# A change to a kernel

A Trainium2 kernel in raw Bass. Each change is traced through the code before it is run; then its result is given, and at the end why.

## The inputs

From the reference program:

~~~python
D_MODEL = 1024
BATCH = 1
SEQ = 1024
DEPTH = 1
CHUNK = 64
GMLP_BLOCK = 128
GMLP_WIDTH = D_MODEL
GMLP_GROUPS = 8
GMLP_GROUP_DIM = GMLP_WIDTH // GMLP_GROUPS
CONV_WIDTH = D_MODEL
CONV_K = 3
PEER_HEADS = 8
PEER_KEY_DIM = 256
PEER_HALF = PEER_KEY_DIM // 2
PEER_N_KEYS = 128
PEER_N_EXPERTS = PEER_N_KEYS * PEER_N_KEYS
PEER_TOPK = 16
PEER_TOKEN_BLOCK = 128
IN_COLS = 2 * GMLP_WIDTH + 3 * CONV_WIDTH + 2 * D_MODEL
DEEPNORM_ALPHA = (2.0 * DEPTH) ** 0.25
DEEPNORM_BETA = (8.0 * DEPTH) ** -0.25
LN_EPS = 1e-5
kernel_name = "hybrid_gmlp_shortconv_peer_deepnorm_adaln"
_drawn_inputs = setup_inputs
def setup_inputs(seed: int = 0) -> dict:
    key = jax.random.key(seed)
    ks = jax.random.split(key, 24)
    nrm = lambda k, shape, s: jax.random.normal(k, shape, jnp.float32) * s
    L, D = DEPTH, D_MODEL
    gate_bias = jnp.concatenate([jnp.zeros((2 * D,)), jnp.ones((D,))] * 2)
    return {
        "x": nrm(ks[0], (BATCH, SEQ, D), 1.0),
        "c": nrm(ks[1], (BATCH, D), 1.0),
        "w_cond": nrm(ks[2], (L, D, 6 * D), 0.5 * D ** -0.5),
        "b_cond": gate_bias[None] + nrm(ks[3], (L, 6 * D), 0.02),
        "w_in": nrm(ks[4], (L, D, IN_COLS), D ** -0.5),
        "gmlp_ln_g": 1.0 + nrm(ks[5], (L, GMLP_WIDTH), 0.05),
        "gmlp_ln_b": nrm(ks[6], (L, GMLP_WIDTH), 0.02),
        "w_spatial": nrm(ks[7], (L, GMLP_GROUPS, GMLP_BLOCK, GMLP_BLOCK), GMLP_BLOCK ** -0.5),
        "b_spatial": 1.0 + nrm(ks[8], (L, GMLP_GROUPS, GMLP_BLOCK), 0.1),
        "conv_w": nrm(ks[9], (L, CONV_K, CONV_WIDTH), CONV_K ** -0.5),
        "p_a": nrm(ks[10], (L, GMLP_WIDTH, D), DEEPNORM_BETA * GMLP_WIDTH ** -0.5),
        "p_b": nrm(ks[11], (L, CONV_WIDTH, D), DEEPNORM_BETA * CONV_WIDTH ** -0.5),
        "w_o": nrm(ks[12], (L, D, D), DEEPNORM_BETA * D ** -0.5),
        "ln1_g": 1.0 + nrm(ks[13], (L, D), 0.05),
        "ln1_b": nrm(ks[14], (L, D), 0.02),
        "w_q_peer": nrm(ks[15], (L, D, PEER_HEADS * PEER_KEY_DIM), D ** -0.5),
        "sub_keys": nrm(ks[16], (L, PEER_HEADS, 2, PEER_N_KEYS, PEER_HALF), PEER_HALF ** -0.5),
        "expert_u": nrm(ks[17], (L, PEER_N_EXPERTS, D), D ** -0.5),
        "expert_v": nrm(ks[18], (L, PEER_N_EXPERTS, D), DEEPNORM_BETA),
        "ln2_g": 1.0 + nrm(ks[19], (L, D), 0.05),
        "ln2_b": nrm(ks[20], (L, D), 0.02),
    }
def setup_inputs(seed=0):
    import zlib
    import numpy as np
    out = dict(_drawn_inputs(seed))
    spreads = {}
    factors = {'gmlp_ln_b': 4.299, 'ln2_b': 2.951}
    for name, (base, spread) in spreads.items():
        noise = np.random.default_rng([zlib.crc32(name.encode()), seed]).standard_normal(out[name].shape)
        drawn = base * np.exp(spread * noise) if base else spread * noise
        out[name] = __import__('jax').numpy.asarray(drawn.astype(out[name].dtype))
    for name, factor in factors.items():
        out[name] = (out[name] * factor).astype(out[name].dtype)
    return out
~~~

## The kernel

This version passes the check below. Parts that the changes do not touch are left out, as marked.

~~~python
from contextlib import ExitStack
import numpy as np
import concourse.bass as bass
from concourse import mybir
ALU = mybir.AluOpType
ACT = mybir.ActivationFunctionType
F32 = mybir.dt.float32
F16 = mybir.dt.float16
U32 = mybir.dt.uint32
I32 = mybir.dt.int32
AX_X = mybir.AxisListType.X
P = 128
D = 1024
# ... lines 14 to 16 left out
HEADS = 8
NKEYS = 128
TOPK = 16
# ... lines 20 to 29 left out
NBLK = {"A": 3, "B": 5}
# ... lines 31 to 34 left out
SB = NBLK["A"]
NT = NTOK["B"]
HB = NT // 2
NGRP = 32
# ... lines 39 to 41 left out
def _order():
# ... lines 43 to 45 left out
    for h in range(HEADS):
        order.append(("A", "Q", h))
        for _ in range(1 + h % 2):
# ... lines 49 to 53 left out
    for h in range(2, HEADS):
        order += [("B", "E", e + i) for i in range(5)] + [("B", "Q", h)]
        e += 5
    order += [("B", "E", i) for i in range(e, 2 * NGRP)]
# ... lines 58 to 60 left out
N_OF = {u: n for n, u in enumerate(UNITS)}
CONVERTED = [x == "A" or kind in "EW" for x, kind, _ in UNITS]
V_OF = [sum(CONVERTED[:n]) for n in range(len(UNITS))]
N_FRONT_CONV = sum(COUNT.values())
# ... lines 65 to 109 left out
X_MOD = X_MIX_A + 2 * SB
X_HB = X_MOD + 1
X_H2A = X_HB + 2 * KD
X_QA = X_H2A + KD
X_MIX_B = X_QA + HEADS * QT["A"]
X_H2B = X_MIX_B + 2 * DB
X_QB = X_H2B + 2 * KD
X_IDX = X_QB + HEADS * QT["B"]
X_G = X_IDX + 6
X_END = X_G + NT // 4
def _h_set(x, first_x, first_h, shift):
    return {"x": x, "shift": shift, "x0": first_x, "h0": first_h,
            "tiles": [(k, lo, hi) for lo, hi in SPLIT[x] for k in range(KD)]}
H_SET = {"HA": _h_set("A", X_HA, 0, 0), "HB": _h_set("B", X_HB, KD, 0), "H2A": _h_set("A", X_H2A, 3 * KD, 2),
         "H2B": _h_set("B", X_H2B, 4 * KD, 2)}
X_MIX = {"A": X_MIX_A, "B": X_MIX_B}
X_Q = {"A": X_QA, "B": X_QB}
N_SPREAD = NT // 32
E_SPREAD = 2 * NGRP - N_SPREAD - 4
SLOTS = SB * HEADS * TOPK
LAG = 24
def _sections():
    k = {("B", "U", u): 0 for u in (1, 2, 3)}
    for u in range(16):
        k["B", "M", u] = 3
    for u in range(4):
        k["B", "O", u] = 1
# ... lines 137 to 143 stand in the diff
        k["B", "W", 2 * g] = left * (g + 1) // groups - left * g // groups
    return k
SECTION = _sections()
SEC_UNITS = [u for u in UNITS if u in SECTION]
SEC_OF = {u: c for c, u in enumerate(SEC_UNITS)}
_AT = [sum(SECTION[u] for u in SEC_UNITS[:c]) for c in range(len(SEC_UNITS) + 1)]
SEC_V = [range(_AT[c], _AT[c + 1]) for c in range(len(SEC_UNITS))]
_DOTTED = [0, LAG // 3, 2 * LAG // 3] + [min(SLOTS, at + LAG) for at in _AT[3:]]
SEC_U = [range(_DOTTED[c], _DOTTED[c + 1]) for c in range(len(SEC_UNITS))]
def _rows():
    rows = []
    for c in range(len(SEC_UNITS)):
        rows += [("u", s, c) for s in SEC_U[c]] + [("v", s, c) for s in SEC_V[c]]
# ... lines 157 to 162 stand in the diff
    _, kind, u = unit
    if kind in "UM":
        return "front"
    if kind == "W":
        return "out"
    if kind == "E" and u >= E_SPREAD:
        return "spread"
    return "rank" if kind == "E" and u < E_SPREAD - 3 else "own"
def _places():
    last, seen, places, at = {}, {}, [], 0
    for m, (_, _, c) in enumerate(ROWS):
        ring = BUFFERS[_buffers_of(SEC_UNITS[c])]
        r = min(ring, key=lambda i: last.get(i, -1))
        places.append((r, last.get(r), seen.get(r, 0)))
        last[r], seen[r] = m, seen.get(r, 0) + 1
# ... lines 178 to 185 stand in the diff
OUT_N = len(OUT_ORDER)
LAST_SHARED = [t for t in OUT_LAST if t in SHARED]
SHARED_POS = [OUT_ORDER.index(t) for t in SHARED]
def trunk_layer(nc, x, c_row, w_cond, b_col, w_front, ln_g, ln_b, w_spat, b_spat, conv_w,
                ln1_g, ln1_b, keys_t, u_units, v_units, u_rows, v_rows, ln2_g, ln2_b, out):
    with ExitStack() as ctx:
        def sb(name, shape, dt=F32):
            return ctx.enter_context(nc.sbuf_tensor(name, shape, dt))
        def sem(name):
            return ctx.enter_context(nc.semaphore(name))
        def v3(ap, a):
            return ap.rearrange("p (a b) -> p a b", a=a)
        w = sb("w", [P, NW, 2, 2048], F16)
        stage = sb("stage", [P, 2, 2048])
        rows = sb("rows", [P, 4, D])
        h2_sp = sb("h2_sp", [P, SB, D])
        acc_sp = sb("acc_sp", [P, SB, D])
        hB = sb("hB", [P, 2, KD, NT], F16)
        R1 = sb("R1", [P, 5120])
        Z = sb("Z", [P, 5120 + 5120 + 3844 + 3072 + 1024])
        ident = sb("ident", [P, P])
        iota_i = sb("iota_i", [P, P], I32)
        iota_jk = sb("iota_jk", [P, TOPK, TOPK], F16)
        cw = sb("cw", [P, KD, 3])
        bcol = sb("bcol", [P, 48])
# ... lines 211 to 220 left out
        weight_sp = sb("weight_sp", [P, SLOTS])
        gate_sp = sb("gate_sp", [P, SLOTS])
        idx_sp = sb("idx_sp", [P, SLOTS], U32)
# ... lines 224 to 228 left out
        acc_flat = acc_sp[:, :, :].rearrange("p a d -> p (a d)")
# ... lines 230 to 233 left out
        xt = {"A": acc_sp[:, :, :], "B": v3(R1[:, :], DB)}
        x2 = {"A": v3(rows_flat[:, 0:3072], SB), "B": v3(zone(R2, 5120), DB)}
# ... lines 236 to 290 left out
        rk = {"A": rank_views(SB, rows_flat, acc_flat, zone(R3 + 3072, 2048)),
              "B": rank_views(DB, zone(R2, 6400), zone(R2 + 6400, 4880), zone(R2 + 11280, 2048))}
        def by_slot(ap):
            return ap.rearrange("p (h k b) -> p b h k", h=HEADS, b=SB)
        idx_f = idx_sp[:, :].bitcast(F32)
        i1_all = {"A": by_slot(weight_sp[:, :]), "B": by_head(zone(R2 + 13328, 640), DB)}
        i2_all = {"A": by_slot(idx_f), "B": by_head(zone(R2 + 13968, 640), DB)}
        s_all = {"A": by_slot(gate_sp[:, :]), "B": by_head(zone(R2 + 14608, 640), DB)}
        row_at = [rows[:, i, :] for i in range(4)]
        row_at += [stage[:, i // 2, 1024 * (i % 2):1024 * (i % 2 + 1)] for i in range(4)]
        row_at += [zone(15248 + 1024 * i, 1024) for i in range(2)]
        row_at += [zone(12288 + 1024 * i, 1024) for i in range(2)]
        row_at += [R1[:, 1024 * i:1024 * (i + 1)] for i in range(5)]
# ... lines 304 to 331 left out
        x_in = {"A": sem("xA_in"), "B": sem("xB_in")}
        x2_in = {"A": sem("x2A_in"), "B": sem("x2B_in")}
# ... lines 334 to 344 left out
        x1_stored = {"A": sem("x1A_stored"), "B": sem("x1B_stored")}
# ... lines 346 to 349 left out
        row_in = [sem(f"row_in{i}") for i in range(17)]
# ... lines 351 to 354 left out
        ident_ready = sem("ident_ready")
        mask_ready = sem("mask_ready")
        tanh_c = sem("tanh_c")
        cond_used = sem("cond_used")
        mod_ready = sem("mod_ready")
        var_ready = sem("var_ready")
        std_ready = sem("std_ready")
        norm_ready = sem("norm_ready")
        th_ready = sem("th_ready")
        h_split = sem("h_split")
        hi_done = sem("hi_done")
        lo_done = sem("lo_done")
        tile_ready = sem("tile_ready")
        tile_free = sem("tile_free")
        x_ready = sem("x_ready")
        x_free = [sem(f"x_free{i}") for i in range(4)]
        evA_free = sem("evA_free")
        evB_free = sem("evB_free")
        evC_free = sem("evC_free")
        x1_ready = sem("x1_ready")
        sc_ready = sem("sc_ready")
        sc_used = sem("sc_used")
        s_shift = sem("s_shift")
        s_exp = sem("s_exp")
        gate_ready = sem("gate_ready")
        slots_ready = sem("slots_ready")
# ... lines 381 to 386 stand in the diff
        oh_ready = sem("oh_ready")
        prod_ready = sem("prod_ready")
        c_hi_ready = sem("c_hi_ready")
        c_ready = sem("c_ready")
        v_ready = sem("v_ready")
        v_free = sem("v_free")
        y_ready = sem("y_ready")
        dve_step = sem("dve_step")
        block = ctx.enter_context(nc.Block())
        def wait(eng, s, value):
            if value > 0:
                eng.wait_ge(s, value)
        def wait_x(eng, a):
            eng.wait_ge(x_ready, a + 1)
        V_LAST = {x: T_OF[N_OF[x, "V", 3]] + NBLK[x] for x in "AB"}
        O_LAST = {"A": T_OF[N_OF["A", "O", 3]] + SB, "B": T_O + 4 * DB}
        M_LAST = {x: done_tile(N_OF[x, "M", 15]) for x in "AB"}
        Q_LAST = {x: done_tile(N_OF[x, "Q", 7]) for x in "AB"}
        E_LAST = done_tile(N_OF["B", "E", 2 * NGRP - 1])
        R_XA, R_XB, R_VA, R_OA, R_HA, R_VB = range(6)
        R_OB = 6
        R_END = R_OB + 2 * DB
        EVA, EVB, EVC = {"A": 0, "B": 10}, {"A": 0, "B": 18}, {"A": 0, "B": 8}
        @block.sync
        def _(sp):
            def store_hl(n):
                sp.wait_ge(lo_done, V_OF[n] + 1)
                f = FRONT[UNITS[n][1]] + UNITS[n][2]
                sp.dma_start(hl_dram[f], w[:, n % NW]).then_inc(hl_stored[n % NW], 16)
            stored = [0]
            def store_to(v):
                while stored[0] <= min(v, N_FRONT_CONV - 1):
                    store_hl(CONV_N[stored[0]])
                    stored[0] += 1
            def load(n):
                x, kind, u = UNITS[n]
                if CONVERTED[n]:
                    v = V_OF[n]
                    store_to(v - 2)
# ... lines 426 to 432 stand in the diff
                f = FRONT[kind] + u
                m = N_OF["A", kind, u]
                if CONVERTED[n - NW]:
                    store_to(V_OF[n - NW])
                sp.wait_ge(hl_stored[m % NW], 16 * STORES[m])
                wait(sp, hl_stored[n % NW], 16 * stored_before(n))
                sp.wait_ge(tile_ready, done_tile(n - NW))
                sp.dma_start(w[:, n % NW], hl_dram[f]).then_inc(w_in[n % NW], 16)
            def cond_pair(i):
                wait(sp, cond_used, i - 3)
                sp.dma_start(cond_ring[i % 4], w_cond[2 * i:2 * i + 2].rearrange("c p k -> p c k")).then_inc(cond_in[i % 4], 16)
            sp.dma_start(c_bc, c_row.partition_broadcast(P)).then_inc(c_in, 16)
            sp.dma_start(bcol[:, :], b_col).then_inc(small_in, 16)
            sp.dma_start(xt["A"], x[0:NTOK["A"]].rearrange("(b p) d -> p b d", p=P)).then_inc(x_in["A"], 16)
            for i in range(8):
                cond_pair(i)
                if i == 5:
                    load(0)
            load(1)
            sp.dma_start(cw[:, :, :], conv_w).then_inc(small_in, 16)
            load(2)
            load(3)
            sp.dma_start(par[:, 0, :], ln_g.partition_broadcast(P)).then_inc(ln_in, 16)
            sp.dma_start(par[:, 1, :], ln_b.partition_broadcast(P)).then_inc(ln_in, 16)
            sp.dma_start(bs_b.rearrange("p g i -> p (g i)"), b_spat.partition_broadcast(P)).then_inc(bs_in, 16)
# ... lines 458 to 467 left out
            sp.wait_ge(tile_ready, M_LAST["A"])
# ... lines 469 to 471 left out
            sp.wait_ge(x_ready, X_MIX_A + 2 * SB)
# ... lines 473 to 481 left out
            sp.dma_start(x1_dram[0:SB].rearrange("b p d -> p b d"), xt["A"]).then_inc(x1_stored["A"], 16)
# ... lines 483 to 500 left out
            sp.wait_ge(tile_ready, M_LAST["B"])
            sp.dma_start(x2["B"], x[NTOK["A"]:S].rearrange("(b p) d -> p b d", p=P)).then_inc(x2_in["B"], 16)
            for b in range(DB):
                sp.wait_ge(x1_ready, 2 + b)
                sp.dma_start(x1_dram[SB + b], xt["B"][:, b, :]).then_inc(x1_stored["B"], 16)
# ... lines 506 to 515 left out
            for b in range(2):
                sp.wait_ge(g_stored[b], 16 * N_SPREAD // 2)
# ... lines 518 to 524 left out
                    load(first_w + 2 * (g + 2) + 1)
                if g + 2 < NGRP:
                    load_group(g + 2)
            sp.wait_ge(x1_stored["A"], 16)
            sp.wait_ge(x1_stored["B"], 16 * DB)
            sp.wait_ge(c_ready, NGRP)
            for b in range(NB):
                sp.dma_start(x_end[b], x1_dram[b]).then_inc(x_end_in, 16)
            sp.dma_start(par_end[:, 0, :], mod_row[5 * D:6 * D].partition_broadcast(P)).then_inc(end_in, 16)
            sp.dma_start(par_end[:, 1, :], ln2_g.partition_broadcast(P)).then_inc(end_in, 16)
            sp.dma_start(par_end[:, 2, :], ln2_b.partition_broadcast(P)).then_inc(end_in, 16)
            for b in range(NB):
                sp.wait_ge(y_ready, b + 1)
                sp.dma_start(out[b * P:(b + 1) * P, :], x_end[b]).then_inc(out_stored, 16)
            sp.wait_ge(out_stored, 16 * NB)
        @block.gpsimd
        def _(pool):
            pool.memset(ident[:, :], 0.0).then_inc(zeroed, 1)
            pool.wait_ge(zeroed, 1)
            pool.affine_select(out=ident[:, :], in_=ident[:, :], compare_op=ALU.not_equal, fill=1.0, base=0,
                               pattern=[[-1, P]], channel_multiplier=1).then_inc(ident_ready, 1)
            pool.iota(iota_i[:, :], pattern=[[1, P]], base=0, channel_multiplier=0).then_inc(ident_ready, 1)
            for i in range(2):
                pool.wait_ge(ws_in, 16 * (i + 1))
                pool.memset(ws_t[64:P, :, 0:64], 0.0).then_inc(mask_ready, 1)
            pool.wait_ge(mask_ready, 2)
# ... lines 551 to 558 stand in the diff
                    if PHASE[m] == "spread":
                        pool.wait_ge(oh_keys_ready, 1)
                    if PHASE[m] == "out":
# ... lines 562 to 571 stand in the diff
                return nc.scalar.activation(dst, src, func, scale=scale)
            def make_hi(n):
                if n >= len(UNITS) or not CONVERTED[n]:
                    return
                v = V_OF[n]
                act.wait_ge(stage_in[v % 2], 16 * (v // 2 + 1))
                if n - NW in STORES:
                    act.wait_ge(hl_stored[n % NW], 16 * STORES[n - NW])
                activation(w[:, n % NW, 0, :], stage[:, v % 2, :], ACT.Copy, WS).then_inc(hi_done, 1)
            def evacuate(t, dst, func=ACT.Copy, scale=DESCALE):
                act.wait_ge(tile_ready, t + 1)
                src = psU[t % 4][:, 0:dst.free_size()] if False else psU[t % 4]
                n = 1
                for d in dst.shape[1:]:
                    n *= d
                activation(dst, src[:, 0:n], func, scale).then_inc(tile_free, 1)
            def feature(n, dst, func=ACT.Copy, scale=DESCALE):
                x, t = UNITS[n][0], T_OF[n]
                for j in range(2):
                    if x == "A":
                        evacuate(t + j, dst[:, j, :], func, scale)
                    else:
                        for half in range(2):
                            evacuate(t + 2 * j + half, dst[:, j, half * HB:(half + 1) * HB], func, scale)
            def root(k, at):
                act.wait_ge(var_ready, k + 1)
                nc.scalar.activation(std[:, at], vare[:, at], ACT.Sqrt).then_inc(std_ready, 1)
            def h_hi_tiles(name, lo, hi):
                h = H_SET[name]
                for i in range(lo, hi):
                    k, first, last = h["tiles"][i]
                    a, n = h["x0"] + i, (last - first) * P
                    act.wait_ge(x_free[a % 4], a // 4 + 1)
                    activation(h_hi[h["x"]][:, k, first * P:last * P], ring[name][:, (h["h0"] + i) % 4, 0:n]
                               ).then_inc(th_ready, 1)
# ... lines 607 to 613 stand in the diff
                if h >= 2:
                    act.wait_ge(sc_used, (HEADS if x == "B" else 0) + h - 1)
                flat = rk[x]["sc"][h % 2].rearrange("p b h k -> p (b h k)")
                for i in range(QT[x]):
                    a = X_Q[x] + QT[x] * h + i
                    n = min(HT, 256 * NBLK[x] - HT * i)
                    wait_x(act, a)
                    activation(flat[:, HT * i:HT * i + n], psX[a % 4][:, 0:n]).then_inc(x_free[a % 4], 1)
            def section_gelu(n):
                if UNITS[n][:2] == ("B", "O") or UNITS[n] == ("B", "Q", 0):
                    return
                if n and UNITS[n - 1] in SEC_OF:
                    gelu_dots(SEC_OF[UNITS[n - 1]])
            act.wait_ge(c_in, 16)
            nc.scalar.activation(c_th, c_bc, ACT.Tanh, scale=0.5).then_inc(tanh_c, 1)
            root(R_XA, slice(0, SB))
            make_hi(0)
            make_hi(1)
            h_hi_tiles("HA", 0, KD)
            make_hi(2)
            make_hi(3)
            for n, (x, kind, u) in enumerate(UNITS):
                if kind == "W":
                    break
                t = T_OF[n]
                if (x, kind, u) in H_AT:
                    h_hi_tiles(*H_AT[x, kind, u])
                if kind == "V":
                    for b in range(NBLK[x]):
                        evacuate(t + b, xt[x][:, b, u * UC:(u + 1) * UC], ACT.Gelu_apprx_tanh)
                        if x == "B" and u == 0 and b == 1:
                            root(R_OA, slice(0, SB))
                        if x == "B" and u == 1 and b == 0:
                            root(R_HA, slice(0, SB))
# ... lines 648 to 673 left out
                elif kind == "O" and x == "A":
                    for b in range(SB):
                        evacuate(t + b, xt[x][:, b, u * UC:(u + 1) * UC])
                elif kind == "O":
                    if u == 0:
                        for b in range(DB):
                            for c in range(4):
                                evacuate(T_O + 4 * b + c, xt[x][:, b, c * UC:(c + 1) * UC])
                            if b:
                                root(R_OB + 2 * (b - 1), slice(SB + b - 1, SB + b))
                                root(R_OB + 2 * (b - 1) + 1, slice(SB + b - 1, SB + b))
                            before = ("B", "O", b - 2) if b >= 2 else ("B", "M", 15)
                            if b != 1:
                                gelu_dots(SEC_OF[before])
# ... lines 688 to 696 left out
                elif kind == "E":
# ... lines 698 to 700 left out
                    slot = v3(a_ring[:, u % 4, :], 2)
                    def spread_out(r):
                        i = u - E_SPREAD
# ... lines 704 to 710 left out
                    spreading = E_SPREAD <= u < E_SPREAD + N_SPREAD
                    if spreading and u >= E_SPREAD + 2:
                        act.wait_ge(g_stored[u % 2], 16 * ((u - E_SPREAD) // 2))
                    for j in range(2):
                        for half in range(2):
                            if spreading:
                                spread_out(2 * j + half)
                            evacuate(t + 2 * j + half, slot[:, j, half * HB:(half + 1) * HB], ACT.Gelu_apprx_tanh)
                if (x, kind, u) == ("A", "V", 1):
                    root(R_XB, slice(SB, NB))
                if n and UNITS[n - 1][1] == "Q":
                    scores(UNITS[n - 1][0], UNITS[n - 1][2])
                make_hi(n + NW)
                if (x, kind, u) == ("A", "V", 3):
                    root(R_VA, slice(0, SB))
                if (x, kind, u) == ("B", "V", 3):
                    root(R_VB, slice(SB, NB))
                if kind == "E":
                    if E_SPREAD <= u < E_SPREAD + N_SPREAD:
                        i = u - E_SPREAD
                        for a in range(X_G + 8 * i + 4, X_G + 8 * i + 8):
                            act.wait_ge(x_free[a % 4], a // 4 + 1)
                        act.dma_start(g_dram[:, :, i, :].rearrange("g p n -> p g n"),
                                      gbuf[i % 2].rearrange("p (g j) t -> p g (j t)", g=NGRP)
                                      ).then_inc(g_stored[i % 2], 16)
                    act.wait_ge(tile_free, t + 4)
                    act.dma_start(a_dram[u // 2, :, 2 * (u % 2):2 * (u % 2) + 2, :], v3(a_ring[:, u % 4, :], 2)
                                  ).then_inc(a_stored[u % 4], 16)
                if (x, kind, u) == ("B", "C", 11):
                    act.wait_ge(s_shift, 1)
                    activation(gate_sp[:, :], gate_sp[:, :], ACT.Exp).then_inc(s_exp, 1)
                if (x, kind, u) == ("B", "E", E_SPREAD - 3):
                    act.wait_ge(s_shift, 2)
                    activation(s_all["B"], s_all["B"], ACT.Exp).then_inc(s_exp, 1)
                section_gelu(n)
            def coefficients_hi(g):
                act.wait_ge(prod_ready, g + 1)
# ... lines 748 to 754 stand in the diff
            section_gelu(first_w)
            for g in range(NGRP):
                if g + 1 < NGRP:
                    coefficients_hi(g + 1)
                for half in range(2):
                    n = first_w + 2 * g + half
                    if n + NW < len(UNITS):
                        act.wait_ge(v_ready, OUT_N * g + DB * (half + 1))
                        make_hi(n + NW)
                section_gelu(first_w + 2 * g + 1)
            for b in range(NB):
                root(R_END + b, slice(b, b + 1))
        @block.vector
        def _(dve):
            V = nc.vector
            count = [0]
            def step(ins):
                count[0] += 1
                return ins.then_inc(dve_step, 1)
            def settle():
                dve.wait_ge(dve_step, count[0])
            def make_lo(n):
                if n >= len(UNITS) or not CONVERTED[n]:
                    return
                v = V_OF[n]
# ... lines 780 to 796 left out
            def aggregate(blocks, parts):
# ... lines 798 to 801 left out
                V.tensor_scalar(vare[:, at], mv[:, at, 1], EPS, None, ALU.add).then_inc(var_ready, 1)
# ... lines 803 to 806 left out
            def normalise(k, dst, src, blocks, first, done=None):
                inverse(k, blocks)
                settle()
                for b in blocks:
                    ins = V.tensor_scalar(dst[:, b - first, :], src[:, b - first, :], mv[:, b, 0:1], rstd[:, b:b + 1],
                                          ALU.subtract, ALU.mult)
                    if done is None or b != blocks[-1]:
# ... lines 814 to 816 left out
            def affine(k, dst, blocks, first, g, shift, done):
                if k is not None:
                    inverse(k, blocks)
                for b in blocks:
                    y = dst[:, b - first, :]
                    step(V.scalar_tensor_tensor(y, y, mv[:, b, 0:1], g, ALU.subtract, ALU.mult))
                settle()
                for b in blocks:
                    y = dst[:, b - first, :]
                    ins = V.scalar_tensor_tensor(y, y, rstd[:, b:b + 1], shift, ALU.mult, ALU.add)
                    if b == blocks[-1] and done is not None:
# ... lines 828 to 830 left out
            def split_h(name, lo, hi):
                h = H_SET[name]
                x, tiles, shift = h["x"], h["tiles"], h["shift"]
                for i in range(lo, hi + 2 * (hi == len(tiles))):
                    if i < len(tiles):
# ... lines 836 to 839 left out
                        V.tensor_scalar(ring[name][:, (h["h0"] + i) % 4, 0:n], psX[a % 4][:, 0:n],
                                        cols[:, shift + 1, k:k + 1], cols[:, shift, k:k + 1], ALU.mult, ALU.add
                                        ).then_inc(x_free[a % 4], 1)
                    if i >= 2:
                        k, first, last = tiles[i - 2]
                        n, at = (last - first) * P, slice(first * P, last * P)
                        dve.wait_ge(th_ready, h["h0"] + i - 1)
                        V.tensor_tensor(h_lo[x][:, k, at], ring[name][:, (h["h0"] + i - 2) % 4, 0:n], h_hi[x][:, k, at],
                                        ALU.subtract).then_inc(h_split, 1)
            def cond_dots(i):
                dve.wait_ge(cond_in[i % 4], 16 * (i // 4 + 1))
                for c in range(2):
                    wc = cond_ring[i % 4][:, c, :]
                    ins = V.scalar_tensor_tensor(wc, wc, 0.5, c_bc, ALU.mult, ALU.mult,
                                                 accum_out=modc[:, 2 * i + c:2 * i + c + 1])
                    if c:
                        ins.then_inc(cond_used, 1)
                    else:
                        step(ins)
            def columns(kind, start):
                step(V.tensor_scalar(cols[:, kind, :], modc[:, start:start + KD], AS, None, ALU.mult))
                step(V.tensor_scalar(cols[:, kind + 1, :], modc[:, start + KD:start + 2 * KD], 1.0, AS, ALU.add, ALU.mult))
                settle()
            def u_row(slot, j, c):
                r, _, uses = PLACES[ROW_OF["u", slot]]
                dve.wait_ge(row_in[r], 16 * (uses + 1))
                V.scalar_tensor_tensor(row_at[r], row_at[r], 1.0, h2_sp[:, slot % SB, :], ALU.mult, ALU.mult,
                                       accum_out=dots[:, c % 4, j:j + 1]).then_inc(row_used, 1)
            def v_row(slot):
# ... lines 869 to 875 stand in the diff
            weighed = [0]
            def weigh(c):
                at = SEC_U[c]
                if c < 0 or not at:
                    return
                weighed[0] += 1
                dve.wait_ge(gelu_ready, weighed[0])
                at = slice(at[0], at[-1] + 1)
                V.scalar_tensor_tensor(weight_sp[:, at], dots[:, c % 4, 0:at.stop - at.start], WS * AS,
                                       gate_sp[:, at], ALU.mult, ALU.mult).then_inc(weight_ready, 1)
            def section(unit):
                if unit not in SEC_OF:
                    return
                c = SEC_OF[unit]
                for j, slot in enumerate(SEC_U[c]):
                    u_row(slot, j, c)
                    yield
                if SEC_V[c]:
                    assert c >= 3 and SEC_V[c][-1] < SEC_U[c - 2].start
                    dve.wait_ge(weight_ready, weighed[0])
# ... lines 896 to 903 stand in the diff
                for _ in section(unit):
                    pass
            dve.wait_ge(ident_ready, 2)
            step(V.tensor_copy(iota_jk[:, :, :], iota_i[:, 0:TOPK].unsqueeze(2).to_broadcast([P, TOPK, TOPK])))
            step(V.memset(modc[:, :], 0.0))
            dve.wait_ge(x_in["A"], 16)
            statistics(xt["A"], blk("A"), 0)
            dve.wait_ge(tanh_c, 1)
            step(V.scalar_tensor_tensor(c_bc, c_th, 1.0, c_bc, ALU.add, ALU.mult))
            normalise(R_XA, xt["A"], xt["A"], blk("A"), 0, norm_ready)
            settle()
            for i in range(8):
                cond_dots(i)
                if i > 5:
                    make_lo(i - 6)
            dve.wait_ge(small_in, 32)
            dve.wait_ge(cond_used, 8)
            settle()
            step(V.tensor_tensor(modc[:, 0:16], modc[:, 0:16], bcol[:, 0:16], ALU.add))
            settle()
            columns(0, 0)
            split_h("HA", 0, KD)
            make_lo(2)
            V.memset(evA["A"][:, :, 0:2], 0.0).then_inc(evA_free, 1)
            make_lo(3)
            def v_statistics(x, n, u):
# ... lines 930 to 941 left out
            def conv_unit(x, n, u):
# ... lines 943 to 945 left out
                if u % 3 == 1:
# ... lines 947 to 957 left out
                    for tap in (1, 2):
                        for j in range(2):
                            ins = V.scalar_tensor_tensor(evC[x][:, j, :], e[:, j, tap:tap + tok], cw[:, 2 * q + j, tap:tap + 1],
                                                         evC[x][:, j, :], ALU.mult, ALU.add)
# ... lines 962 to 972 left out
            def mix_out(x):
                for i in range(2 * NBLK[x]):
# ... lines 975 to 977 left out
                    ins = V.tensor_tensor(mixb[x][:, g:g + 4, b * P:(b + 1) * P],
                                          psX[a % 4][:, :].rearrange("p (g i) -> p g i", g=4),
                                          bs_b[:, g:g + 4, :], ALU.add)
# ... lines 981 to 993 left out
            def merge_unit(x, n, u):
# ... lines 995 to 998 left out
                if u % 4 == 1:
                    V.scalar_tensor_tensor(evAd[x], evB[x], 1.0, evAd[x], ALU.add, ALU.mult).then_inc(evB_free, 1)
                    return
                V.scalar_tensor_tensor(evC[x], evB[x], 1.0, evC[x], ALU.add, ALU.mult).then_inc(evB_free, 1)
                dve.wait_ge(evB_free, EVB[x] + 10 + 2 * q + 2)
                V.tensor_tensor(evAd[x], evAd[x], evC[x], ALU.add).then_inc(evC_free, 1)
# ... lines 1005 to 1009 left out
            def o_unit_A(n, u):
# ... lines 1011 to 1016 left out
                step(V.tensor_tensor(y, y, row(par[:, 0, at], SB), ALU.mult))
                settle()
                step(V.scalar_tensor_tensor(y, x2["A"][:, :, at], ALPHA, y, ALU.mult, ALU.add))
                settle()
                for b in range(SB):
                    step(V.bn_stats(stats[:, b, u, :], xt["A"][:, b, at]))
                settle()
            def after_o_A():
# ... lines 1025 to 1030 left out
                step(V.tensor_scalar(par[:, 1, :], par[:, 1, :], 1.0, None, ALU.add))
                settle()
                step(V.tensor_tensor(h2_sp[:, :, :], x2["A"], row(par[:, 1, :], SB), ALU.mult))
                settle()
                V.tensor_tensor(h2_sp[:, :, :], h2_sp[:, :, :], row(par[:, 0, :], SB), ALU.add).then_inc(h2_ready, 1)
            def o_block_B(b):
# ... lines 1037 to 1041 left out
                blocks = range(SB + b, SB + b + 1)
                step(V.tensor_tensor(y, y, par[:, 0, :], ALU.mult))
                settle()
                step(V.scalar_tensor_tensor(y, xb, ALPHA, y, ALU.mult, ALU.add))
                settle()
                statistics(xt["B"], blocks, SB)
                affine(R_OB + 2 * b, xt["B"], blocks, SB, par[:, 1, :], par[:, 2, :], x1_ready)
                dve.wait_ge(x1_ready, 2 + b)
                statistics(xt["B"], blocks, SB)
                normalise(R_OB + 2 * b + 1, x2["B"], xt["B"], blocks, SB, norm_ready)
# ... lines 1052 to 1072 left out
            def rank(x, h):
# ... lines 1074 to 1082 left out
                yield
                best16_second(items)
                V.tensor_copy(k["idx16"], idx).then_inc(sc_used, 1)
                for first, rows_, columns in ((0, slice(0, 4), slice(0, TOPK)), (64, slice(4, TOPK), slice(0, 4))):
                    n, m = rows_.stop - rows_.start, columns.stop
                    dst = cand[:, :, first:first + n * m].rearrange("p b (i j) -> p b i j", i=n)
                    step(V.tensor_tensor(dst, vals[:, :, 0, rows_].unsqueeze(3).to_broadcast([P, nb, n, m]),
                                         vals[:, :, 1, columns].unsqueeze(2).to_broadcast([P, nb, n, m]), ALU.add))
                settle()
                yield
                items = [(tops[:, b, :], sel[:, b, :], cand[:, b, :], k["cand2"][:, b, :]) for b in range(nb)]
                best16_first(items)
                yield
                best16_second(items)
                def slot(dst):
                    return dst[:, :, h, :]
                step(V.tensor_copy(slot(s_all[x]), tops))
# ... lines 1100 to 1107 left out
                step(V.scalar_tensor_tensor(k["at_f"], k["sel_bf"], -12.0, k["sel_af"], ALU.add, ALU.max))
                settle()
                step(V.tensor_scalar(k["off_f"], k["at_f"], 4.0, 48.0, ALU.mult, ALU.add))
# ... lines 1111 to 1117 left out
                for half, dst in ((0, i1_all[x]), (1, i2_all[x])):
                    yield
# ... lines 1120 to 1126 left out
                    for n in (8, 4, 2):
                        step(V.tensor_tensor(cmp_t[:, :, 0:n, :], cmp_t[:, :, 0:n, :], cmp_t[:, :, n:2 * n, :], ALU.add))
                        settle()
                    step(V.tensor_tensor(slot(dst), cmp_t[:, :, 0, :], cmp_t[:, :, 1, :], ALU.add))
# ... lines 1131 to 1138 left out
            def gates(x, done):
# ... lines 1140 to 1142 left out
                step(V.tensor_reduce(total, s4, AX_X, ALU.add))
# ... lines 1144 to 1149 left out
            def slots_A():
                step(V.scalar_tensor_tensor(idx_f, weight_sp[:, :], float(NKEYS), idx_f, ALU.mult, ALU.add))
# ... lines 1152 to 1154 left out
            def rank_some(x, h, pieces):
                if (x, h) not in ranks:
                    ranks[x, h] = rank(x, h)
                for _ in range(pieces):
# ... lines 1159 to 1189 left out
            def spreads(unit):
                return unit[1] == "E" and unit[2] >= E_SPREAD - 1
            n_pairs = 24
            pair = 8
            for n, unit in enumerate(UNITS):
# ... lines 1195 to 1197 left out
                if x == "A" and kind != "Q" and n % 2 == 0 and n >= 2 and pair < n_pairs:
                    cond_dots(pair)
                    pair += 1
                    if pair == n_pairs:
                        dve.wait_ge(cond_used, n_pairs)
                        settle()
                        V.tensor_tensor(modc[:, 16:48], modc[:, 16:48], bcol[:, 16:48], ALU.add).then_inc(mod_ready, 1)
# ... lines 1205 to 1211 left out
                if x == "B" and kind == "C" and 1 <= u <= DB:
                    after_v("B", R_VB, range(SB + u - 1, SB + u))
                if kind == "V":
                    if (x, u) == ("A", 1):
                        dve.wait_ge(x_in["B"], 16)
                        statistics(xt["B"], blk("B"), SB)
                    if (x, u) == ("A", 2):
                        normalise(R_XB, xt["B"], xt["B"], blk("B"), SB, norm_ready)
# ... lines 1220 to 1256 left out
                if kind == "E" and u < E_SPREAD - 4:
# ... lines 1258 to 1264 left out
                if kind == "E" and u == E_SPREAD - 4:
                    rank_some("B", 7, 9)
                    shift_scores("B")
                if kind == "E" and u == E_SPREAD - 2:
                    gates("B", 2)
                if kind == "E" and u == E_SPREAD - 1:
                    idx_t()
                if kind == "E" and u >= E_SPREAD + N_SPREAD:
                    make_lo(n + NW - 1)
                    rows_of(unit)
                elif kind == "E" and u >= E_SPREAD:
                    rest = section(unit)
                    for q in range(8 * (u - E_SPREAD), 8 * (u - E_SPREAD) + 8):
# ... lines 1278 to 1283 left out
                    for _ in rest:
# ... lines 1285 to 1302 left out
            def shared_out(g, i):
                pos = SHARED_POS[i] if g < NGRP - 1 else OUT_LAST.index(SHARED[i])
                dve.wait_ge(v_ready, OUT_N * g + pos + 1)
                dst = acc[:, i, :]
                wait(dve, v_free, 3 * (g - 1) + i + 1)
                if g == 0:
                    V.tensor_copy(dst, ps_shared[:, :]).then_inc(v_free, 1)
                else:
                    V.tensor_tensor(dst, ps_shared[:, :], dst, ALU.add).then_inc(v_free, 1)
            product(0)
            coefficients_lo(0)
            for g in range(NGRP):
                rest = section(("B", "W", 2 * g))
                def some(k):
                    for _ in range(k):
                        next(rest, None)
                some(1)
                make_lo(first_w + 2 * g + NW - 1)
                if g + 1 < NGRP:
                    shared_out(g, 0)
                    product(g + 1)
                some(2)
                if g + 1 < NGRP:
                    shared_out(g, 1)
                    coefficients_lo(g + 1)
                make_lo(first_w + 2 * g + NW)
                some(2)
                if g + 1 < NGRP:
# ... lines 1331 to 1337 stand in the diff
                y = y_end[b % 2]
                if b < SB:
                    step(V.scalar_tensor_tensor(y, acc_sp[:, b, :], DESCALE, par_end[:, 0, :], ALU.mult, ALU.mult))
                else:
                    persistent = [t for t in OUT_ORDER if t not in SHARED]
                    for half in range(2):
                        tile = (b - SB, half)
                        at = slice(half * HT, (half + 1) * HT)
                        dve.wait_ge(v_ready, OUT_N * (NGRP - 1) + OUT_LAST.index(tile) + 1)
                        if tile in SHARED:
                            i = SHARED.index(tile)
                            shared_out(NGRP - 1, i)
                            dve.wait_ge(v_free, 3 * (NGRP - 1) + LAST_SHARED.index(tile) + 1)
                            src = acc[:, i, :]
                        else:
                            src = ps_out[persistent.index(tile)][:, :]
                        step(V.scalar_tensor_tensor(y[:, at], src, DESCALE, par_end[:, 0, at], ALU.mult, ALU.mult))
                settle()
                step(V.scalar_tensor_tensor(x_end[b], x_end[b], ALPHA, y, ALU.mult, ALU.add))
                settle()
                for half in range(2):
                    step(V.bn_stats(stats[:, b, half, :], x_end[b][:, half * HT:(half + 1) * HT]))
                settle()
                aggregate(range(b, b + 1), 2)
                inverse(R_END + b, range(b, b + 1))
                step(V.scalar_tensor_tensor(x_end[b], x_end[b], mv[:, b, 0:1], par_end[:, 1, :], ALU.subtract, ALU.mult))
                settle()
                V.scalar_tensor_tensor(x_end[b], x_end[b], rstd[:, b:b + 1], par_end[:, 2, :],
                                       ALU.mult, ALU.add).then_inc(y_ready, 1)
# ... lines 1367 to 1369 left out
        def _(pe):
# ... lines 1371 to 1374 left out
            def product(ps, lhs, rhs, chunks, start=True, stop=True, between=None):
                n = len(chunks)
                for s, k in enumerate(chunks):
# ... lines 1378 to 1390 left out
            def feature_unit(n, hl, between=None):
# ... lines 1392 to 1396 left out
                for j in range(2):
                    for i, (lo, hi) in enumerate(parts):
# ... lines 1399 to 1430 left out
            def q_scores(x, n, h):
# ... lines 1432 to 1435 left out
                for i in range(QT[x]):
                    ps = x_tile(X_Q[x] + QT[x] * h + i)
                    for m, (b, half) in enumerate(pairs[4 * i:4 * i + 4]):
# ... lines 1439 to 1445 left out
            for n, (x, kind, u) in enumerate(UNITS):
# ... lines 1447 to 1475 left out
                elif (x, kind) == ("B", "O"):
                    if u == 0:
# ... lines 1478 to 1482 left out
                        for i, (lo, hi) in enumerate(SPLIT["B"]):
# ... lines 1484 to 1489 left out
                elif kind == "E" and E_SPREAD <= u < E_SPREAD + N_SPREAD:
                    def spread(r, s):
                        if s not in (2, 6):
                            return
                        q = 8 * (u - E_SPREAD) + 2 * r + (s == 6)
# ... lines 1495 to 1506 left out
                if (x, kind, u) == ("B", "E", E_SPREAD - 2):
# ... lines 1508 to 1524 left out
            for g in range(NGRP):
                pe.wait_ge(c_ready, g + 1)
                for i, (b, half) in enumerate(OUT_ORDER if g < NGRP - 1 else OUT_LAST):
# ... lines 1528 to 1542 left out
def kernel(**inputs):
# ... lines 1544 to 1547 left out
    part = {name: w_in[4 * i:4 * i + 4] for i, name in enumerate(("u", "v", "gB", "gC", "z", "ga", "gb"))}
# ... lines 1549 to 1584 left out
~~~

## The check

Each version is built for the chip and then run in the instruction-level simulator with its race detector on. The run must end, and the outputs must be finite and agree with the reference within bounds. A version can fail by a data race, a semaphore race, a deadlock, NaN or inf, wrong values, a read of memory that it has not written, or a refusal by the build. The simulator fills memory that was never written with NaN and refuses most reads of bytes that still belong to an earlier tile.

## Change 1, to the kernel above

~~~diff
--- before.py
+++ after.py
@@ -137,7 +137,7 @@
     for h in range(HEADS):
         k["B", "Q", h] = 2
     for e in range(2 * NGRP):
-        k["B", "E", e] = 2 + e % 2 if e < E_SPREAD else 1 + e % 2 if e < E_SPREAD + N_SPREAD else 3
+        k["B", "E", e] = 2 if E_SPREAD <= e < E_SPREAD + N_SPREAD else 3
     groups = NGRP - 1
     left = SLOTS - sum(k.values())
     for g in range(groups):
@@ -157,6 +157,11 @@
     return rows
 ROWS = _rows()
 ROW_OF = {row[:2]: m for m, row in enumerate(ROWS)}
+BY_POOL = [table == "v" and slot % SB == SB - 1 for table, slot, _ in ROWS]
+POOL_USED = [sum(BY_POOL[:m + 1]) for m in range(len(ROWS))]
+ROWS_USED = [m + 1 - POOL_USED[m] for m in range(len(ROWS))]
+POOL_LEAD = 5
+WEIGHED = [sum(1 for c in range(len(SEC_U)) if SEC_U[c] and SEC_U[c][0] <= slot) for slot in range(SLOTS)]
 BUFFERS = {"front": [0, 1, 2, 3, 4, 5, 6, 7], "own": [0, 1, 2, 3], "rank": [0, 1, 2, 3, 8, 9],
            "spread": [0, 1, 2, 3, 10, 11], "out": [0, 1, 2, 3, 12, 13, 14, 15, 16]}
 def _buffers_of(unit):
@@ -178,8 +183,8 @@
     return places
 PLACES = _places()
 PHASE = [_buffers_of(SEC_UNITS[c]) for _, _, c in ROWS]
-FRONT_ROWS = max(m for m, (r, _, _) in enumerate(PLACES) if 4 <= r < 8) + 1
-SPREAD_ROWS = max(m for m, (r, _, _) in enumerate(PLACES) if r in (10, 11)) + 1
+FRONT_ROWS = max(m for m, (r, _, _) in enumerate(PLACES) if 4 <= r < 8)
+SPREAD_ROWS = max(m for m, (r, _, _) in enumerate(PLACES) if r in (10, 11))
 SHARED = ((1, 0), (4, 0), (2, 1))
 OUT_ORDER = [(b, half) for half in range(2) for b in range(DB)]
 OUT_LAST = [(b, half) for b in range(DB) for half in range(2)]
@@ -381,6 +386,7 @@
         h2_ready = sem("h2_ready")
         acc_zeroed = sem("acc_zeroed")
         row_used = sem("row_used")
+        pool_used = sem("pool_used")
         gelu_ready = sem("gelu_ready")
         weight_ready = sem("weight_ready")
         oh_keys_ready = sem("oh_keys_ready")
@@ -426,7 +432,8 @@
                     if v >= 2:
                         sp.wait_ge(lo_done, v - 1)
                     if (x, kind, u) in (("B", "E", 0), ("B", "E", 1)):
-                        sp.wait_ge(row_used, FRONT_ROWS)
+                        sp.wait_ge(row_used, ROWS_USED[FRONT_ROWS])
+                        sp.wait_ge(pool_used, POOL_USED[FRONT_ROWS])
                     src = u_units[u] if kind == "E" else v_units[u] if kind == "W" else w_front[FRONT[kind] + u]
                     sp.dma_start(stage[:, v % 2, :], src).then_inc(stage_in[v % 2], 16)
                     return
@@ -551,8 +558,24 @@
             pool.wait_ge(slots_ready, 1)
             pool.wait_ge(h2_ready, 1)
             pool.memset(acc_sp[:, :, :], 0.0).then_inc(acc_zeroed, 1)
+            def add_row(m):
+                _, slot, c = ROWS[m]
+                r, _, uses = PLACES[m]
+                pool.wait_ge(row_in[r], 16 * (uses + 1))
+                pool.wait_ge(weight_ready, WEIGHED[slot])
+                if slot >= SB:
+                    pool.wait_ge(pool_used, POOL_USED[m] - 1)
+                dst = acc_sp[:, slot % SB, :]
+                nc.gpsimd.scalar_tensor_tensor(dst, row_at[r], weight_sp[:, slot:slot + 1], dst,
+                                               ALU.mult, ALU.add).then_inc(pool_used, 1)
+            pool.wait_ge(acc_zeroed, 1)
+            added = 0
             for m, (table, slot, _) in enumerate(ROWS):
                 r, before, _ = PLACES[m]
+                while added <= m - POOL_LEAD or before is not None and added <= before:
+                    if BY_POOL[added]:
+                        add_row(added)
+                    added += 1
                 if m and PHASE[m] != PHASE[m - 1]:
                     if PHASE[m] == "rank":
                         pool.wait_ge(norm_ready, 5 + DB)
@@ -562,10 +585,15 @@
                         for i in range(4):
                             pool.wait_ge(a_stored[i], 16 * 16)
                 if before is not None:
-                    pool.wait_ge(row_used, before + 1)
+                    pool.wait_ge(row_used, ROWS_USED[before])
+                    if POOL_USED[before]:
+                        pool.wait_ge(pool_used, POOL_USED[before])
                 pool.indirect_dma_start(row_at[r], None, u_rows if table == "u" else v_rows,
                                         bass.IndirectOffsetOnAxis(ap=idx_sp[:, slot:slot + 1], axis=0)
                                         ).then_inc(row_in[r], 16)
+            for m in range(added, len(ROWS)):
+                if BY_POOL[m]:
+                    add_row(m)
         @block.scalar
         def _(act):
             def activation(dst, src, func=ACT.Copy, scale=1.0):
@@ -607,7 +635,7 @@
             def gelu_dots(c):
                 k = len(SEC_U[c])
                 if k:
-                    act.wait_ge(row_used, ROW_OF["u", SEC_U[c][-1]] + 1)
+                    act.wait_ge(row_used, ROWS_USED[ROW_OF["u", SEC_U[c][-1]]])
                     d = dots[:, c % 4, 0:k]
                     activation(d, d, ACT.Gelu_apprx_tanh).then_inc(gelu_ready, 1)
             def scores(x, h):
@@ -748,7 +776,8 @@
                 if g >= 2:
                     act.wait_ge(v_ready, OUT_N * (g - 1))
                 else:
-                    act.wait_ge(row_used, SPREAD_ROWS)
+                    act.wait_ge(row_used, ROWS_USED[SPREAD_ROWS])
+                    act.wait_ge(pool_used, POOL_USED[SPREAD_ROWS])
                 activation(c_hi[g % 2], A_t[g % 2]).then_inc(c_hi_ready, 1)
             first_w = N_OF["B", "W", 0]
             coefficients_hi(0)
@@ -869,7 +898,7 @@
                 r, _, uses = PLACES[ROW_OF["v", slot]]
                 dve.wait_ge(row_in[r], 16 * (uses + 1))
                 if slot >= SB:
-                    dve.wait_ge(row_used, ROW_OF["v", slot - SB] + 1)
+                    dve.wait_ge(row_used, ROWS_USED[ROW_OF["v", slot - SB]])
                 dst = acc_sp[:, slot % SB, :]
                 V.scalar_tensor_tensor(dst, row_at[r], weight_sp[:, slot:slot + 1], dst,
                                        ALU.mult, ALU.add).then_inc(row_used, 1)
@@ -896,8 +925,9 @@
                     if c < 4:
                         dve.wait_ge(acc_zeroed, 1)
                 for slot in SEC_V[c]:
-                    v_row(slot)
-                    yield
+                    if not BY_POOL[ROW_OF["v", slot]]:
+                        v_row(slot)
+                        yield
                 if c >= 2:
                     weigh(c - 2)
             def rows_of(unit):
@@ -1331,7 +1361,8 @@
                     shared_out(g, 2)
                 for _ in rest:
                     pass
-            dve.wait_ge(row_used, len(ROWS))
+            dve.wait_ge(row_used, ROWS_USED[-1])
+            dve.wait_ge(pool_used, POOL_USED[-1])
             dve.wait_ge(end_in, 48)
             dve.wait_ge(x_end_in, 16 * NB)
             def close(b):
~~~

### Trace

1. The hunks in diff order.
- `_sections`: B/E units get 2 v rows in the spread range and 3 elsewhere.
- New tables `BY_POOL`, `POOL_USED`, `ROWS_USED`, `POOL_LEAD`, `WEIGHED`.
- `FRONT_ROWS` and `SPREAD_ROWS` lose their `+ 1`.
- New semaphore `pool_used`.
- The sp load of E 0 and E 1 into `stage` waits on both counts.
- Pool gets `add_row`, writing `acc_sp[:, 2, :]`, with a catch-up loop, a second reuse wait and a tail.
- `gelu_dots`, `coefficients_hi` and `v_row` take new counts.
- `section` skips Pool's rows.
- The close waits on both semaphores.

2. Section counts. NT = 640, N_SPREAD = 20, E_SPREAD = 64 - 20 - 4 = 40. Rows: M 48, O 4, Q 16, E 44*3 + 20*2 = 172, total 240. `left` = 384 - 240 = 144 over 31 groups, so 4 or 5 per W section. The assertion `SEC_V[c][-1] < SEC_U[c - 2].start` for W: at + 4 against at - 10 + 24, which holds; at the cap the start is 384 and the last slot 383. For M 0 (c = 3): last slot 2 against SEC_U[1].start = 8. No u section exceeds the front's 8 columns of `dots`.

3. Count meaning. `ROWS_USED[m] = m + 1 - POOL_USED[m]` is inclusive of m and counts only Vector rows. Row 29 is v slot 2 (24 front u rows, then u 24..26 and v 0..2). `BY_POOL[29]` is true, so POOL_USED[29] = 1 and ROWS_USED[29] = 29. Vector increments `row_used` for rows 0..28, which is 29. Does dropping `+ 1` from `FRONT_ROWS` leave the wait one short? Both constants now serve only as indices into inclusive tables, so the last row is still counted.

4. Front boundary. Rows 0..119 cycle over eight buffers; row 119 is buffer 7 and v slot 47, with 47 % 3 = 2, hence Pool's. `sp.wait_ge(pool_used, POOL_USED[FRONT_ROWS])` waits for 16 adds. Could Pool withhold the sixteenth until something that needs E 0? The own ring holds 0..3: rows 120..123 have `before` 112..115, all in M 15. At m = 124 the loop runs `added <= 119` before the wait for row 120. That add needs only its own row, an old weight and Pool's preceding add, so it is reached without E 0. Both `stage` loads are then ordered after Pool's and Vector's reads.

5. Weights. `weigh(0)` runs at the end of section 2, giving count 1. WEIGHED[2] = 1, and WEIGHED[8] = 2. For an M slot in the middle, say 23 (section 10), WEIGHED is 3, and those weights were formed around section 4. For any v slot the assertion puts its u section at c - 3 or earlier, weighed by the end of section c - 1. All rows up to that point precede m, and their DMAs have been issued because Pool adds only indices below the current m. A cycle between `weight_ready` and `row_in` therefore does not form. Different columns of `weight_sp` are written while Pool reads completed ones.

6. Accumulator. Slot % 3 = 2 goes only to Pool, so its block is never touched by Vector in between. The memset is followed by `pool.wait_ge(acc_zeroed, 1)`. Each later add waits `POOL_USED[m] - 1`, the preceding add. The Trainium skill's GPSIMD reference warns that consecutive Pool instructions are no barrier between cores; here a completion wait stands between them. Vector's `v_row` for slot s waits for the row of s - 3, which is also a Vector row.

7. Buffer reuse. A DMA into r waits `ROWS_USED[before]` and `POOL_USED[before]`. If `before` is Pool's own, does the add come later in the program than the wait? The clause `before is not None and added <= before` issues it first. In the own ring `before` is m - 4, while the lead alone reaches m - 5, so the clause is what closes this. `row_in[r]` is waited at `16 * (uses + 1)` before the next DMA into r is issued, so no two increments compete for one wait. A Vector wait that skips Pool's turn uses a larger later value, whose DMA was issued behind Pool's completed read.

8. Buffers 8 and 9, at Z 15248..17296, had only Vector as reader. Later owners of that area stand in omitted lines. Could Vector overwrite it around `idx_t()` in E 39 while Pool still reads an E 36 row? E 37 and E 38 use only buffers 0..3 with six rows each. The last E 38 DMA has `before` at or after E 37, and waits `POOL_USED[before]`, which includes every Pool row of E 36. Vector waited `row_in` for E 38's rows that it consumes, the middle ones also following E 37 reuse. The order reaches Vector before E 39.

9. Buffers 10 and 11. `coefficients_hi(0)` waits `POOL_USED[SPREAD_ROWS]`. The last such row is near the end of E 63. Does Pool need W progress to add it? The out phase waits only for `a_stored` at 256, set by Activation in its E loop before `coefficients_hi(0)`. The first out rows take never-used buffers 12..16 with `before` None, five of them, so the lead of 5 is reached without a W row being consumed. No hang there. `coefficients_lo` has its wait in omitted lines; from its operands it follows the high part, but that line is not printed.

10. The last trips. Pool's tail adds rows from `added` to the end, once each. Vector's close waits `ROWS_USED[-1]` = 768 - 128 = 640 and `POOL_USED[-1]` = 128, before `acc_sp[:, b, :]` is read. sp's end loads wait on `c_ready` and not on rows; where `x_end` and `par_end` lie is omitted, and Vector's own last rows already ran past that point in the passing version.

11. Consumers of the generator. Pool's rows no longer yield; `next(rest, None)` in `some` tolerates an early end and `for _ in rest` drains it, so `weigh(c - 2)` still runs. `gelu_dots` waits for the last u row by the Vector count, which is exact.

12. Operands of Pool's `scalar_tensor_tensor`: `row_at[r]`, a [P, 1] fp32 scalar and `dst`, all fp32 in SBUF, none in PSUM. The Trainium skill does not say whether this opcode is accepted on that engine; the multiply and add are ordinary elementwise work.

13. Weighing. No printed line gives a race, a short count or a cycle. The riskiest new access is Pool's read of a row buffer before the next gather; the `added <= before` clause with `pool.wait_ge(pool_used, POOL_USED[before])` closes it. What remains is acceptance of the Pool instruction and the omitted placement of late buffers. The forecast is a pass.

Verdict before the run: it passes the check (chance of passing: 79 in 100).

### Result

The version was refused by the build.

~~~text
ValueError: I-1065: Engine Pool is invalid for TensorScalarPtr instruction. Must be DVE. A scalar_tensor_tensor runs only on the Vector engine (DVE), and the compiler refuses the program. Use nc.vector.scalar_tensor_tensor
  line 1613, in kernel: trunk_layer(nc, *args, out)
  line 547, in trunk_layer: @block.gpsimd
  line 577, in _: add_row(added)
  line 569, in add_row: nc.gpsimd.scalar_tensor_tensor(dst, row_at[r], weight_sp[:, slot:slot + 1], dst,
~~~

## Trying a fix

Step 12 leaves the acceptance of this opcode open; the build now settles it. The build rejects I-1065, the `nc.gpsimd.scalar_tensor_tensor` in `add_row`, at line 569, because a TensorScalarPtr instruction of that form must be on DVE. Line 577 is only the catch-up call and line 547 the Pool block. Change 1 moved the accumulation from `v_row` to Pool and kept Vector's fused instruction, so no wait or count is involved. The tail's `add_row(m)` goes through the same line, and no other printed Pool line uses the opcode. A repair has to form row times weight plus `dst` on Pool with instructions it has: a `tensor_tensor` multiply with the weight broadcast along the row, then a `tensor_tensor` add. The add reads what the multiply wrote, so a completion wait must stand between them. Returning the rows to Vector would undo the change.

~~~diff
--- before.py
+++ after.py
@@ -388,4 +388,5 @@
         row_used = sem("row_used")
         pool_used = sem("pool_used")
+        pool_scaled = sem("pool_scaled")
         gelu_ready = sem("gelu_ready")
         weight_ready = sem("weight_ready")
@@ -567,6 +568,8 @@
                     pool.wait_ge(pool_used, POOL_USED[m] - 1)
                 dst = acc_sp[:, slot % SB, :]
-                nc.gpsimd.scalar_tensor_tensor(dst, row_at[r], weight_sp[:, slot:slot + 1], dst,
-                                               ALU.mult, ALU.add).then_inc(pool_used, 1)
+                nc.gpsimd.tensor_tensor(row_at[r], row_at[r], weight_sp[:, slot:slot + 1].to_broadcast([P, D]),
+                                        ALU.mult).then_inc(pool_scaled, 1)
+                pool.wait_ge(pool_scaled, POOL_USED[m])
+                nc.gpsimd.tensor_tensor(dst, row_at[r], dst, ALU.add).then_inc(pool_used, 1)
             pool.wait_ge(acc_zeroed, 1)
             added = 0
~~~

Both replacements are plain fp32 SBUF operations that Pool runs. `POOL_USED[m]` includes row m, so the wait on `pool_scaled` counts exactly this multiply. The product overwrites only the gathered row, and every reuse wait on `pool_used` follows the add. The separate rounding is fp32. One more semaphore and the [P, 1] broadcast are small risks; the larger one is a race or reuse in omitted lines that the build refusal hid. Chance of passing: 80 in 100.

The patched version passed the check.

The run confirms that the two `tensor_tensor` calls build on Pool and that the waits hold in the simulator; the patched version was not run on a chip. The patch cures the fault for the check, and Pool keeps its 128 rows. It gives up the single fused instruction: the product overwrites the gathered row, and each add waits for its multiply. No other printed place needs mending.

## Why change 1 failed

The rule that decides the case comes from the build's message: an engine accepts only its own set of opcodes, and the fused `scalar_tensor_tensor` is outside Pool's, whatever the operands and waits are. Before the change these adds ran as `V.scalar_tensor_tensor` in `v_row`, on the engine that the rule asks for.

On a chip. The build refuses this version, so no program exists and nothing reaches a chip.

The trace in hindsight. Step 12 went wrong. It looked at the right call, then wrote "the multiply and add are ordinary elementwise work" and let operand dtypes and memory weigh against the doubt about the opcode. That the arithmetic is simple does not show that the fused opcode exists on Pool.

The printed code gave a warning. Every printed `scalar_tensor_tensor` of the kernel before the change is a `V.` call, and the printed Pool block issues only `memset`, `affine_select`, `iota` and indirect DMAs. Step 13 kept the doubt as a remainder and still forecast a pass.

Step 4 has a false detail: rows 112 and 113 lie in M 14, since M 15 holds rows 114 to 119. Its conclusion stands. Step 7 says too broadly that in the own ring `before` is m - 4: rows 120 to 123 have `before` 112 to 115, which is m - 8. The clause `added <= before` holds at any distance, so its conclusion stands too.

The counts recheck: 240 v rows before W, 144 left, 640 Vector rows and 128 Pool rows. The refused version never ran, so its result tested none of the ordering; the patched version keeps those waits and passed.

To carry over. When a change moves a compute instruction to another engine, check that this very opcode is allowed there before tracing its waits. A fused `scalar_tensor_tensor` belongs to the Vector engine, and an opcode that the passing kernel never issues on the new engine is an open risk.
